# A change to a kernel

A Trainium2 kernel in raw Bass. Each change is traced through the code before it is run; then its result is given, and at the end why.

## The inputs

From the reference program:

~~~python
D_MODEL = 1024
BATCH = 1
SEQ = 256
DEPTH = 2
DEC_BATCH = 8
DEC_SEQ = 8
PAST_LEN = 1024
PAGE_SIZE = 128
HEAD_DIM = 64
N_MIX_HEADS = D_MODEL // HEAD_DIM
A_HEADS = 6
B_HEADS = 5
C_HEADS = N_MIX_HEADS - A_HEADS - B_HEADS
C_DK = 64
C_DV = HEAD_DIM
D_MIX = (A_HEADS + B_HEADS) * HEAD_DIM + C_HEADS * C_DV
D_FF = 2816
MOBA_BLOCK = 256
MOBA_TOPK = 3
MOBA_Q_BLOCK = 16
FOX_Q_BLOCK = 128
HGRN_CHUNK = 64
ROPE_THETA = 10000.0
FOX_BIAS_INIT = 2.0
EPS = 1e-6
NEG_BIG = -1e30
IN_SPLIT_SIZES = (A_HEADS * HEAD_DIM,) * 3 + (B_HEADS * HEAD_DIM,) * 3 + (B_HEADS,) + (C_HEADS * C_DK, C_HEADS * C_DK, C_HEADS * C_DV, C_HEADS * C_DV)
D_IN = sum(IN_SPLIT_SIZES)
kernel_name = 'hymba_moba_fox_hgrn2_macaron_step'
~~~

The reference program's inputs, by name, type and shape:

~~~text
x_prompt: float32 [1, 256, 1024]
x_sample: float32 [8, 8, 1024]
cache_moba_k: float32 [2, 80, 128, 6, 64]
cache_moba_v: float32 [2, 80, 128, 6, 64]
cache_fox_k: float32 [2, 80, 128, 5, 64]
cache_fox_v: float32 [2, 80, 128, 5, 64]
cache_fox_logf: float32 [2, 80, 128, 5]
state_hgrn: float32 [2, 8, 5, 64, 64]
page_table: int32 [8, 8]
norm_ffn1_g: float32 [2, 1024]
ffn1_w_gate: float32 [2, 1024, 2816]
ffn1_w_up: float32 [2, 1024, 2816]
ffn1_w_down: float32 [2, 2816, 1024]
norm_mix_g: float32 [2, 1024]
w_in: float32 [2, 1024, 3397]
fox_f_bias: float32 [2, 5]
hgrn_lb_logits: float32 [2, 320]
hgrn_norm_g: float32 [2, 64]
w_out: float32 [2, 1024, 1024]
norm_ffn2_g: float32 [2, 1024]
ffn2_w_gate: float32 [2, 1024, 2816]
ffn2_w_up: float32 [2, 1024, 2816]
ffn2_w_down: float32 [2, 2816, 1024]
norm_final_g: float32 [1024]
~~~

## The kernel

This version passes the check below. Parts that the changes do not touch are left out, as marked.

~~~python
import itertools
from contextlib import ExitStack
import numpy as np
import concourse.bass as bass
from concourse import mybir
F32 = mybir.dt.float32
F32R = mybir.dt.float32r
I32 = mybir.dt.int32
U32 = mybir.dt.uint32
ALU = mybir.AluOpType
ACT = mybir.ActivationFunctionType
AX = mybir.AxisListType
ds = bass.ds
D, SEQ, DEPTH, DB, DS = 1024, 256, 2, 8, 8
PAST, PAGE = 1024, 128
HD, AH, BH, CH = 64, 6, 5, 5
FF = 2816
NS = DB * DS
NT = SEQ + NS
KT_D = D // 128
FT = FF // 128
NPG = PAST // PAGE
NPOOL = DB * NPG * 5 // 4
BLK = 256
NBLK = PAST // BLK
EPS, NEG = 1e-6, -1e30
# ... lines 27 to 33 stand in the diff
_c = 0
for _n, _w in (("qa", AW), ("ka", AW), ("va", AW), ("qf", BW), ("kf", BW), ("vf", BW), ("ff", BH),
# ... lines 36 to 39 left out
TILES, T = [], {}
for _n in ("qa", "qf", "ka", "kf", "va", "vf", "ic", "ff", "qc", "fc", "gc"):
    T[_n] = len(TILES)
# ... lines 43 to 59 left out
C, _w0 = {}, 0
# ... lines 61 to 67 stand in the diff
def constants():
    c = np.zeros((128, NC_COLS), np.float32)
    def put(name, a):
        o, w = C[name]
        c[:a.shape[0], o:o + w] = a.reshape(a.shape[0], w)
# ... lines 73 to 83 left out
    half = HD // 2
# ... lines 85 to 103 left out
    nm = np.full((NS, DB, DS), NEG)
    for b in range(DB):
        for t in range(DS):
            nm[(k // DS == b) & (k % DS <= t), b, t] = 0.0
# ... lines 108 to 121 stand in the diff
    for L in range(DEPTH):
        order += [(L, "forget"), (L, "new", 0), (L, "new", 1)]
        order += [(L, "keys", 0, u) for u in range(3)]
        order += [(L, "new_turned")]
        for i in range(BLOCKS):
            q, n = divmod(i, NBLK)
# ... lines 128 to 134 stand in the diff
                order += [(L, "end_keys", tt) for tt in range(3)]
            if i == END0 + 2:
                order += [(L, "prompt_state")]
            if i == END0 + 3:
                order += [(L, "states", j) for j in range(3)]
# ... lines 140 to 146 stand in the diff
RING = 3
UNIT = {name: n for n, name in enumerate(ring_units())}
ring_bank = lambda *name: UNIT[name] % RING
# ... lines 150 to 152 left out
    reads, previous, done, last = {}, {}, {}, {}
    for name in ring_units():
        bank, act = ring_bank(*name), read_by_act(name)
# ... lines 156 to 158 left out
        last[bank] = name
    return reads, previous
READS, PREVIOUS = ring_reads()
class Chain:
    def __init__(self, eng, sem):
        self.eng, self.sem, self.base, self.n = eng, sem, 0, 0
    def mark(self, ins):
        self.n += 1
        return ins.then_inc(self.sem, 1)
    def catch_up(self):
        self.eng.wait_ge(self.sem, self.base + self.n)
    def link(self, ins):
        self.mark(ins)
        self.catch_up()
# ... lines 173 to 178 left out
def trunk(nc, a, outs):
    ctx = ExitStack()
    with ctx:
        def sb(name, shape, dt=F32, into=ctx):
            return into.enter_context(nc.sbuf_tensor(name, shape, dt))
        def sem(name):
            return ctx.enter_context(nc.semaphore(name))
        X = sb("X", [128, KT_D * NT + 64])
        xt = lambda k: X[:, k * NT:(k + 1) * NT]
        K = sb("K", [128, NC_COLS])
        cst = lambda name: K[:, C[name][0]:C[name][0] + C[name][1]]
        gains = sb("gains", [128, DEPTH * 24 + 8])
        lbt = sb("lbt", [128, DEPTH, 6])
# ... lines 192 to 204 stand in the diff
        with ExitStack() as r8:
            key_pages = sb("key_pages", [128, 4, 768], F32, r8)
            weight_rows = sb("weight_rows", [ROWS, PAST], F32, r8)
# ... lines 208 to 214 stand in the diff
            wlo.append(sb("wlo1", [128, 8, 256], F32R, r0))
        idle = sb("idle", [128, 2 * 8 * 256])
# ... lines 217 to 219 left out
        value_pages = sb("value_pages", [128, NPG, AW + BW])
# ... lines 221 to 224 left out
        P = sb("P", [128, 32 * NT + 64])
        pt = lambda n: P[:, n * NT:(n + 1) * NT]
        p3 = lambda n: P[:, n * NT:(n + 3) * NT].rearrange("p (j t) -> p j t", j=3)
        tokp = sb("tokp", [128, 2, 5 * 384])
        toks = sb("toks", [128, 5 * 384])
        tok = lambda tt: tokp[:, tt, :] if tt < 2 else toks[:, :]
# ... lines 231 to 235 left out
        end_keys_t = sb("end_keys_t", [128, 3, 384])
# ... lines 237 to 247 stand in the diff
        past_logf = [b[1 + l][0:DB * NPG, 0:PAGE * BH] for l in range(DEPTH)]
        x_rows = [P[:, n * D:(n + 1) * D] for n in range(3)]
# ... lines 250 to 253 left out
        mixed = P[:, T["va"] * NT:(T["va"] + 8) * NT].rearrange("p (j t) -> p j t", j=8)
        V_ = lambda i, j: b[i][:, j * NT:(j + 1) * NT]
        VH = [(0, 0, 0), (0, 1, 1), (1, 0, 2), (1, 1, 3), (2, 0, 3), (2, 1, 4)]
        probs = [idle[:, 384 * n:384 * n + 384] for n in range(4)]
# ... lines 258 to 264 stand in the diff
        a_cross = idle[:, 0:CH * 128].rearrange("p (h t) -> p h t", h=CH)
        PS = ctx.enter_context(nc.psum_tensor("PS", [128, 8, 512], F32))
# ... lines 267 to 277 left out
        vector_step, scalar_step = sem("vector_step"), sem("scalar_step")
# ... lines 279 to 287 left out
        win_ready, win_used = sem("win_ready"), sem("win_used")
        rot_ready, roped = sem("rot_ready"), sem("roped")
        qf_scaled = sem("qf_scaled")
# ... lines 291 to 303 left out
        v_in = [sem(f"v_in{j}") for j in range(NPG)]
        read_act = [sem(f"read_act{j}") for j in range(RING)]
        read_dve = [sem(f"read_dve{j}") for j in range(RING)]
        was_read = lambda *name: ((read_act if read_by_act(name) else read_dve)[ring_bank(*name)], READS[name])
# ... lines 308 to 320 stand in the diff
        block = ctx.enter_context(nc.Block())
# ... lines 322 to 331 left out
        def settle(eng):
            eng.sem_inc(waited, 1)
# ... lines 334 to 445 left out
        def _(pool):
# ... lines 447 to 452 left out
                    bass.IndirectOffsetOnAxis(ap=page_column[:, 1 + l:2 + l].bitcast(U32), axis=0)).then_inc(past_logf_in, 16)
# ... lines 454 to 468 stand in the diff
            def hi(s, use, nk=8):
                act.wait_ge(raw_in[s], (use + 1) * 32)
                act.wait_ge(w_free[s], use + 1)
                act.activation(whi[s][:, 0:nk, :], raw[s][:, 0:nk, :], ACT.Copy).then_inc(hi_done[s], 1)
            def norm(w):
                ch.link(act.activation(junk[:, :], cst("eps"), ACT.Sqrt))
                act.wait_ge(ms_ready, w + 1)
                act.activation(rstd[:, :], PS[:, 7, 0:NT], ACT.Sqrt, bias=cst("eps"), scale=1.0 / D).then_inc(rms_ready, 1)
# ... lines 477 to 530 left out
            for L in range(DEPTH):
# ... lines 532 to 551 left out
                for j in range(3):
                    act.activation(b[0][:, j * NT:(j + 1) * NT], b[3][:, j * NT:(j + 1) * NT], ACT.Ln,
                                   bias=lbt[:, L, j:j + 1], scale=lbt[:, L, 3 + j:4 + j]).then_inc(rec_logf_ready, 1)
                for n in range(1, 15, 2):
# ... lines 556 to 558 left out
                    act.activation(tok(tt)[0:r, g * 384:(g + 1) * 384], PS[0:r, 4 + n % 4, 0:384], ACT.Copy).then_inc(rows_copied_act, 1)
                def copy_keys(i, u):
                    bank = ring_bank(L, "keys", i, u)
                    act.wait_ge(keys_turned, (L * BLOCKS + i) * 3 + u + 1)
# ... lines 563 to 585 stand in the diff
                        c0, c1 = ((0, 128), (128, 384))[t]
                        act.activation(probs[h % 4][:, c0:c1], probs[h % 4][:, c0:c1], ACT.Exp,
                                       bias=prob_stats[:, 4 * (h % 4) + t:4 * (h % 4) + t + 1],
                                       accum_out=prob_stats[:, 16 + 4 * (h % 4) + t:17 + 4 * (h % 4) + t]).then_inc(prompt_exp_ready, 1)
                def copy_probs(n):
                    act.wait_ge(prompt_probs_turned, L * NH + n + 1)
                    if n >= 2:
                        act.wait_ge(prompt_out_ready, L * NH + n - 1)
                    act.activation(probs_t[n % 2], PS[:, 6, 0:384], ACT.Copy).then_inc(prompt_probs_copied, 1)
# ... lines 595 to 621 left out
                def prompt_out_hi():
                    act.wait_ge(mixed_ready, L + 1)
                    act.wait_ge(prompt_out_copied, L * 6 + 6)
                    act.activation(oh[:, :, 0:SEQ], mixed[:, :, 0:SEQ], ACT.Copy).then_inc(out_hi_ready, 1)
                copy_keys(0, 0)
                copy_keys(0, 2)
                for i in range(BLOCKS):
                    q, n = divmod(i, NBLK)
                    if i == END0 + 5:
                        rec_rstd()
# ... lines 632 to 639 stand in the diff
                        copy_probs(i - 3)
# ... lines 641 to 648 left out
                    if i == END0 + 7:
# ... lines 650 to 656 stand in the diff
                act.wait_ge(outputs_copied, (L + 1) * DB)
                act.activation(oh[:, :, SEQ:NT], mixed[:, :, SEQ:NT], ACT.Copy).then_inc(out_hi_ready, 1)
# ... lines 659 to 668 left out
        def _(dve):
# ... lines 670 to 672 left out
            def give(s, n=1):
                dve.sem_inc(s, n)
# ... lines 675 to 774 left out
            def later_pages():
# ... lines 776 to 779 left out
                for pg in range(NPG - 2, -1, -1):
                    link(dve.tensor_tensor(l4(later)[:, :, pg:pg + 1], l4(later)[:, :, pg + 1:pg + 2], l4(lft)[:, :, pg + 1:pg + 2], ALU.add))
                give(later_pages_ready)
# ... lines 783 to 799 stand in the diff
                norm(L * 3 + 1)
                dve.wait_ge(rstd_ready, L * 3 + 2)
                settle(dve)
                def projected(i, more):
                    u = L * USES + OFF["win"] + i
                    for c in range(2):
                        for j in range(2):
                            n = 2 * c + j
                            tile_done(dve, j, win_ready, L * 16 + 2 * i + c, c, u)
# ... lines 809 to 815 stand in the diff
                settle(dve)
# ... lines 817 to 819 left out
                dve.wait_ge(win_used, L * 32 + 36)
# ... lines 821 to 840 left out
                dve.tensor_tensor_scan(ncn[:, 0:NT], cst("reset")[0:BH, :], pt(T["ff"])[0:BH, :], 0.0, ALU.mult, ALU.subtract).then_inc(lf_ready, 1)
                for n in range(0, 15, 2):
# ... lines 843 to 845 left out
                    dve.tensor_copy(tok(tt)[0:r, g * 384:(g + 1) * 384], PS[0:r, 4 + n % 4, 0:384]).then_inc(rows_copied_dve, 1)
                bank = ring_bank(L, "forget")
# ... lines 848 to 872 stand in the diff
                    bank = ring_bank(L, "keys", i, u)
                    dve.wait_ge(keys_turned, (L * BLOCKS + i) * 3 + u + 1)
                    if L * BLOCKS + i >= 2:
                        dve.wait_ge(block_scores_done, L * BLOCKS + i - 1)
# ... lines 877 to 890 stand in the diff
                give(new_scores_masked)
                copy_keys(0, 1)
                bank = ring_bank(L, "new_turned")
# ... lines 894 to 929 stand in the diff
                    dve.wait_ge(value_sums_ready, Q + 1)
                    if Q:
                        dve.wait_ge(outputs_turned, Q)
                    dve.tensor_scalar(out_rows, PS[0:ROWS, bank, 0:256], row_stats[:, 1:2], None, ALU.mult).then_inc(read_dve[bank], 1)
# ... lines 934 to 950 stand in the diff
                q3, g3, k3 = p3(T["qc"]), p3(T["gc"]), p3(T["fc"])
# ... lines 952 to 1188 left out
        def _(te):
# ... lines 1190 to 1256 left out
            def turn_past():
# ... lines 1258 to 1262 left out
            def sum_past():
                te.wait_ge(later_pages_ready, 1)
# ... lines 1265 to 1277 stand in the diff
                def project(i, first):
                    for s in range(2):
                        chunk(s, L * USES + OFF["win"] + i)
                        for j in range(2):
                            te.wait_ge(win_used, L * 32 + i * 4 + 2 * s + j + 1)
                            dense(PS[:, 2 * s + j, 0:NT], s, slice(128 * j, 128 * j + 128), (xh, xl),
                                  [(k, k, ALLR) for k in range(KT_D)], True, True,
                                  (xl_ready, (L * 3 + 1) * KT_D) if first and s == 0 and j == 0 else None).then_inc(w_free[s] if j else win_ready, 1)
# ... lines 1286 to 1292 stand in the diff
                settle(te)
                with te.Fori(1 + len(extra), WIN) as i:
                    project(i, False)
                te.wait_ge(win_used, L * 32 + 36)
                for n in range(6):
                    if n >= 2:
                        te.wait_ge(roped, L * 6 + n - 1)
                    te.matmul(PS[:, 4 + n % 2, 0:NT], cst("perm"), pt(ROPED[n]), start=True, stop=True).then_inc(rot_ready, 1)
                te.wait_ge(roped, L * 6 + 6)
                for n in range(15):
# ... lines 1303 to 1306 left out
                    for j in range(3):
                        at = (t0 + j) * NT + tt * 128
                        last = te.transpose(PS[:, 4 + n % 4, 128 * j:128 * j + 128], P[:, at:at + 128], ident)
                    last.then_inc(rows_turned, 1)
                def ring(*name):
                    if PREVIOUS[name]:
                        te.wait_ge(*was_read(*PREVIOUS[name]))
                    settle(te)
                    return ring_bank(*name)
                te.wait_ge(lf_ready, L + 1)
                bank = ring(L, "forget")
                for tt in range(3):
                    at = T["ff"] * NT + tt * 128
# ... lines 1320 to 1331 stand in the diff
                    for j in range(4):
                        a_, pr = divmod(4 * u + j, 6)
# ... lines 1334 to 1342 stand in the diff
                te.wait_ge(new_scores_masked, L + 1)
                for b_ in range(DB):
                    last = te.transpose(PS[0:ROWS, bank, 64 * b_:64 * b_ + 64], newb[:, b_, :], ident[0:NS, 0:NS])
                last.then_inc(new_scores_turned, 1)
                def block_scores(i):
                    q, n = divmod(i, NBLK)
# ... lines 1349 to 1394 stand in the diff
                    for m in range(2):
# ... lines 1396 to 1604 left out
def kernel(**inputs):
# ... lines 1606 to 1613 left out
    outs = {n: nc.dram_tensor("out_" + n, s, F32, kind="ExternalOutput").ap() for n, s in OUTS}
# ... lines 1615 to 1617 left out
~~~

## The check

Each version is built for the chip and then run in the instruction-level simulator with its race detector on. The run must end, and the outputs must be finite and agree with the reference within bounds. A version can fail by a data race, a semaphore race, a deadlock, NaN or inf, wrong values, a read of memory that it has not written, or a refusal by the build. The simulator fills memory that was never written with NaN and refuses most reads of bytes that still belong to an earlier tile.

## Change 1, to the kernel above

~~~diff
--- before.py
+++ after.py
@@ -27,7 +27,7 @@
 SCALE = HD ** -0.5
 AW, BW = AH * HD, BH * HD
 NH = AH + BH
-ROWS = NH * DS
+ROWS = 112
 LEVELS = 7
 _THIRD = [0, 128, 192]
 _col = {}
@@ -61,7 +61,7 @@
 for _n, _w in (("ident", 128), ("ones", 128), ("blk", 128), ("perm", 128), ("cos", NT), ("sin", NT),
                ("causal", 384), ("lmask", (LEVELS + 1) * 128), ("reset", NT), ("newmask", DB * DS),
                ("later", 128), ("seqof", DB), ("place", NBLK),
-               ("hsel", 64), ("rowsel", DEPTH * DB), ("eps", 1)):
+               ("bsel", 64), ("eps", 1)):
     C[_n] = (_w0, _w)
     _w0 += _w
 NC_COLS = _w0
@@ -108,14 +108,17 @@
     put("newmask", nm)
     put("later", (i[:, None] > i[None, :]).astype(np.float32))
     put("seqof", (k[:, None] // DS == np.arange(DB)[None, :]).astype(np.float32))
-    r = np.arange(DEPTH * BH * DB)
-    put("hsel", ((32 + np.arange(64))[None, :] // DS == AH + (r[:, None] // DB) % BH).astype(np.float32))
-    q = np.arange(DEPTH * DB)
-    put("rowsel", ((r[:, None] // (BH * DB) == q[None, :] // DB) & (r[:, None] % DB == q[None, :] % DB)).astype(np.float32))
+    bsel = np.zeros((128, 2, 32))
+    for e, (g, at) in enumerate(((0, 0), (0, 8), (1, 0), (1, 8), (0, 16))):
+        bsel[64 + e, g, at:at + DS] = 1.0
+    put("bsel", bsel)
     put("eps", np.full((128, 1), EPS))
     put("place", np.tile(2.0 ** np.arange(NBLK), (128, 1)))
     return c
-GROUPS = ((0, 256), (256, 256), (512, 192))
+GROUP_TILES = ((1, 0), (2, 0), (3, 5), (4, 5))
+GROUP_ROWS = (32, 32, 32, 16)
+GROUP_PAIR = (128, 256, 384, 512)
+GROUP_REST = ((0, 128), (64, 192), (640, 128))
 BLOCKS = DB * NBLK
 def ring_units():
     order = []
@@ -128,7 +131,7 @@
             if i + 1 < BLOCKS:
                 order += [(L, "keys", i + 1, u) for u in range(3)]
             if q >= 1:
-                order += {0: [], 1: [(L, "weights", q - 1, 0), (L, "weights", q - 1, 1)], 2: [(L, "values", q - 1)], 3: [(L, "out", q - 1)]}[n]
+                order += {0: [], 1: [(L, "weights", q - 1, u) for u in range(3)], 2: [(L, "values", q - 1)], 3: [(L, "out", q - 1)]}[n]
             if i == LEVEL0:
                 order += [(L, "sample", 0)]
             if i == END0:
@@ -140,7 +143,7 @@
             if i == END0 + 4:
                 order += [(L, "squares", j) for j in range(3)]
         q = DB - 1
-        order += [(L, "weights", q, 0), (L, "weights", q, 1), (L, "values", q), (L, "out", q)]
+        order += [(L, "weights", q, u) for u in range(3)] + [(L, "values", q), (L, "out", q)]
     return order
 LEVEL0 = 14
 END0 = LEVEL0 + 9
@@ -192,13 +195,11 @@
         gh = sb("gh", [128, DEPTH])
         fb = sb("fb", [BH, DEPTH])
         pages = sb("pages", [1, DB * NPG], I32)
-        brow = sb("brow", [DEPTH * BH * DB, PAST])
-        qz = sb("qz", [128, DB, 6, 32])
+        past = sb("past", [128, DEPTH * BH * DB * NPG])
+        qz = sb("qz", [128, DB, 8, 32])
         ncn = sb("ncn", [BH, NT + 64])
         tokn = sb("tokn", [NS, BH])
         junk = sb("junk", [128, 1])
-        with ExitStack() as r7:
-            sel = sb("sel", [DEPTH * BH * DB, DB, 64], F32, r7)
         sqsum = sb("sqsum", [128, NT])
         rstd = sb("rstd", [128, NT])
         tmp = [sb(f"tmp{j}", [128, NT]) for j in range(4)]
@@ -208,7 +209,7 @@
         raw = [sb(f"raw{s}", [128, 8, 256]) for s in range(2)]
         with ExitStack() as r9:
             keys_t = [sb(f"keys_t{n}", [128, 12, 128], F32, r9) for n in range(2)]
-            weight_cols = sb("weight_cols", [128, 9, 96], F32, r9)
+            weight_cols = sb("weight_cols", [128, 9, ROWS], F32, r9)
         whi, wlo = [sb("whi0", [128, 8, 256], F32R)], [sb("wlo0", [128, 8, 256], F32R)]
         with ExitStack() as r0:
             whi.append(sb("whi1", [128, 8, 256], F32R, r0))
@@ -237,11 +238,11 @@
         states = sb("states", [128, 3, DB, 64])
         new_row_all = sb("new_row_all", [ROWS, DB, NS])
         gate_bias = sb("gate_bias", [ROWS, NBLK + 1])
-        gate_sums = sb("gate_sums", [48, 4, NBLK])
-        block_max = sb("block_max", [ROWS, DB, NBLK + 1])
+        gate_sums = sb("gate_sums", [64, 4, NBLK])
+        minus_max = sb("minus_max", [ROWS, DB, NBLK + 1])
         masked_max = sb("masked_max", [ROWS, NBLK + 1])
-        exp_bias = sb("exp_bias", [ROWS, NBLK + 1])
-        exp_sums = sb("exp_sums", [ROWS, NBLK + 1])
+        factors = sb("factors", [ROWS, NBLK + 1])
+        exp_sums = sb("exp_sums", [ROWS, DB, NBLK + 1])
         row_stats = sb("row_stats", [ROWS, 2])
         gain_rows = b[4][:, 0:128]
         page_column = b[0][0:DB * NPG, 0:1 + DEPTH].bitcast(I32)
@@ -258,7 +259,9 @@
         probs_t = [idle[:, 384 * n:384 * n + 384] for n in range(4, 6)]
         prob_stats = idle[:, 2304:2352]
         out_rows = idle[0:ROWS, 3640:3896]
-        new_weights = idle[0:ROWS, 3896:3960]
+        scaled = [tokp[0:ROWS, n // 2, 768 * (n % 2):768 * (n % 2) + 256] for n in range(NBLK)]
+        new_scaled = toks[0:ROWS, 0:NS]
+        past_of = past[:, :].rearrange("p (l h b g) -> p l b g h", l=DEPTH, h=BH, b=DB)
         newb = weight_rows[0:NS, 0:DB * ROWS].rearrange("p (b c) -> p b c", b=DB)
         spread_values = [x[0:NS, 0:512] for x in (b[0], P[:, T["qc"] * NT:], P[:, T["fc"] * NT:], b[3], b[2])]
         a_blocks = idle[:, 2352:2352 + CH * 256].rearrange("p (h t) -> p h t", h=CH)
@@ -308,13 +311,15 @@
         pads_cleared, decode_queries_ready, sample_sums_taken = (sem(n) for n in ("pads_cleared", "decode_queries_ready", "sample_sums_taken"))
         forget_turned, new_scores_ready, new_scores_masked, new_scores_turned = (
             sem(n) for n in ("forget_turned", "new_scores_ready", "new_scores_masked", "new_scores_turned"))
-        keys_turned, block_scores_done, block_scores_read, exp_bias_ready, weights_ready = (
-            sem(n) for n in ("keys_turned", "block_scores_done", "block_scores_read", "exp_bias_ready", "weights_ready"))
+        keys_turned, block_scores_done, block_max_ready, row_max_ready, weights_ready = (
+            sem(n) for n in ("keys_turned", "block_scores_done", "block_max_ready", "row_max_ready", "weights_ready"))
+        past_in, new_max_ready, new_weights_ready, factors_ready, weights_scaled = (
+            sem(n) for n in ("past_in", "new_max_ready", "new_weights_ready", "factors_ready", "weights_scaled"))
         weights_turned, values_used, value_sums_ready, outputs_scaled, outputs_turned, outputs_copied = (
             sem(n) for n in ("weights_turned", "values_used", "value_sums_ready", "outputs_scaled", "outputs_turned", "outputs_copied"))
         x_turned, gains_turned, gains_ready, past_logf_turned, past_sums_ready, later_pages_ready = (
             sem(n) for n in ("x_turned", "gains_turned", "gains_ready", "past_logf_turned", "past_sums_ready", "later_pages_ready"))
-        past_sums_copied, past_sums_turned = sem("past_sums_copied"), sem("past_sums_turned")
+        past_sums_copied = sem("past_sums_copied")
         out_hi_ready, out_lo_ready = sem("out_hi_ready"), sem("out_lo_ready")
         y_turned, y_copied, f_out = sem("y_turned"), sem("y_copied"), sem("y_out")
         out_tok, out_st = sem("out_tok"), sem("out_state")
@@ -454,15 +459,49 @@
             pool.wait_ge(page_table_in, 16)
             vmv = a["cache_moba_v"].rearrange("l n p h d -> p (l n) (h d)")
             vfv = a["cache_fox_v"].rearrange("l n p h d -> p (l n) (h d)")
+            pool.wait_ge(past_sums_copied, 1)
             for L in range(DEPTH):
-                pool.wait_ge(win_used, L * 32 + 36)
-                settle(pool)
-                for q in range(DB):
+                def add_past(i):
+                    q, n = divmod(i, NBLK)
+                    if i < 2:
+                        pool.wait_ge(pads_cleared, L + 1)
+                    else:
+                        pool.wait_ge(keys_turned, 3 * (L * BLOCKS + i - 1))
+                    pg = 2 * (n % 2)
+                    pool.tensor_copy(key_pages[:, pg:pg + 2, AW + BW:AW + BW + BH], past_of[:, L, q, 2 * n:2 * n + 2, :]).then_inc(past_in, 1)
+                def load_values(q):
                     for pg in range(NPG):
                         pool.wait_ge(values_used, (L * DB + q) * NPG + pg + 1)
                         page = pool.value_load(pages[0:1, q * NPG + pg:q * NPG + pg + 1], min_val=0, max_val=NPOOL - 1)
                         pool.dma_start(value_pages[:, pg, 0:AW], vmv[:, ds(page + L * NPOOL, 1), :].rearrange("p a c -> p (a c)")).then_inc(v_in[pg], 16)
                         pool.dma_start(value_pages[:, pg, AW:AW + BW], vfv[:, ds(page + L * NPOOL, 1), :].rearrange("p a c -> p (a c)")).then_inc(v_in[pg], 16)
+                def scale_weights(q):
+                    Q = L * DB + q
+                    if q == 0:
+                        pool.wait_ge(out_tok, (L + 1) * 160)
+                    pool.wait_ge(factors_ready, Q + 1)
+                    pool.wait_ge(weights_ready, (Q + 1) * NBLK)
+                    if Q:
+                        pool.wait_ge(weights_turned, 3 * Q)
+                    for n in range(NBLK):
+                        pool.tensor_scalar(scaled[n], weight_rows[:, 256 * n:256 * n + 256], factors[:, n:n + 1], None, ALU.mult).then_inc(weights_scaled, 1)
+                    pool.wait_ge(new_weights_ready, Q + 1)
+                    pool.tensor_scalar(new_scaled, new_row_all[:, q, :], factors[:, NBLK:NBLK + 1], None, ALU.mult).then_inc(weights_scaled, 1)
+                pool.wait_ge(win_used, L * 32 + 36)
+                settle(pool)
+                add_past(0)
+                add_past(1)
+                load_values(0)
+                add_past(2)
+                for i in range(BLOCKS):
+                    q, n = divmod(i, NBLK)
+                    if i + 3 < BLOCKS:
+                        add_past(i + 3)
+                    if n == 0 and q >= 1:
+                        scale_weights(q - 1)
+                    if n == 2 and q >= 1:
+                        load_values(q)
+                scale_weights(DB - 1)
         @block.scalar
         def _(act):
             ch = Chain(act, scalar_step)
@@ -563,23 +602,34 @@
                     if L * BLOCKS + i >= 2:
                         act.wait_ge(block_scores_done, L * BLOCKS + i - 1)
                     act.activation(keys_t[i % 2][:, 4 * u:4 * u + 4, :], PS[:, bank, :].rearrange("p (j c) -> p j c", j=4), ACT.Copy).then_inc(read_act[bank], 1)
-                def weights(q):
+                def block_exp(i):
+                    q, n = divmod(i, NBLK)
                     Q = L * DB + q
-                    act.wait_ge(exp_bias_ready, Q + 1)
+                    if i == 0:
+                        act.wait_ge(new_scores_turned, L + 1)
+                    act.wait_ge(block_max_ready, Q * NBLK + n + 1)
                     if Q:
-                        act.wait_ge(weights_turned, 2 * Q)
-                    for n in (0, 2, 1, 3):
-                        act.activation(weight_rows[:, 256 * n:256 * n + 256], PS[0:ROWS, 3 + n % 2, 256 * (n // 2):256 * (n // 2) + 256], ACT.Exp,
-                                       bias=exp_bias[:, n:n + 1], accum_out=exp_sums[:, n:n + 1]).then_inc(weights_ready, 1)
-                    act.activation(new_weights, new_row_all[:, q, :], ACT.Exp, bias=exp_bias[:, NBLK:NBLK + 1],
-                                   accum_out=exp_sums[:, NBLK:NBLK + 1]).then_inc(weights_ready, 1)
+                        act.wait_ge(weights_scaled, 5 * (Q - 1) + n + 1)
+                    act.activation(weight_rows[:, 256 * n:256 * n + 256], PS[0:ROWS, 3 + n % 2, 256 * (n // 2):256 * (n // 2) + 256], ACT.Exp,
+                                   bias=minus_max[:, q, n:n + 1], accum_out=exp_sums[:, q, n:n + 1]).then_inc(weights_ready, 1)
+                def new_exp(q):
+                    if q == 0:
+                        act.wait_ge(new_max_ready, L + 1)
+                    act.activation(new_row_all[:, q, :], new_row_all[:, q, :], ACT.Exp, bias=minus_max[:, q, NBLK:NBLK + 1],
+                                   accum_out=exp_sums[:, q, NBLK:NBLK + 1]).then_inc(new_weights_ready, 1)
+                def block_factors(q):
+                    Q = L * DB + q
+                    act.wait_ge(row_max_ready, Q + 1)
+                    if Q:
+                        act.wait_ge(weights_scaled, 5 * Q)
+                    act.activation(factors[:, :], masked_max[:, :], ACT.Exp, bias=row_stats[:, 0:1]).then_inc(factors_ready, 1)
                 def copy_weights(q):
                     Q = L * DB + q
                     bank = ring_bank(L, "weights", q, 0)
-                    act.wait_ge(weights_turned, 2 * Q + 1)
+                    act.wait_ge(weights_turned, 3 * Q + 1)
                     if Q:
                         act.wait_ge(value_sums_ready, Q)
-                    act.activation(weight_cols[:, 0:5, 0:ROWS], PS[:, bank, 0:440].rearrange("p (g c) -> p g c", g=5), ACT.Copy).then_inc(read_act[bank], 1)
+                    act.activation(weight_cols[:, 0:4, :], PS[:, bank, 0:4 * ROWS].rearrange("p (g c) -> p g c", g=4), ACT.Copy).then_inc(read_act[bank], 1)
                 def prompt_exp(h):
                     for t in range(2):
                         act.wait_ge(prompt_max_ready, L * 2 * NH + 2 * h + t + 1)
@@ -632,8 +682,12 @@
                     if i + 1 < BLOCKS:
                         copy_keys(i + 1, 0)
                         copy_keys(i + 1, 2)
+                    if i >= 1:
+                        block_exp(i - 1)
                     if n == 0 and q >= 1:
-                        weights(q - 1)
+                        block_factors(q - 1)
+                    if n == 2:
+                        new_exp(q)
                     if 1 <= i <= NH:
                         prompt_exp(i - 1)
                     if 3 <= i <= NH + 2:
@@ -650,7 +704,8 @@
                         prompt_out_hi()
                     if n == 1 and q >= 1:
                         copy_weights(q - 1)
-                weights(DB - 1)
+                block_exp(BLOCKS - 1)
+                block_factors(DB - 1)
                 copy_weights(DB - 1)
                 act.wait_ge(block_scores_done, (L + 1) * BLOCKS)
                 hi(0, L * USES + OFF["wout"], 5)
@@ -783,17 +838,17 @@
             def past_sums():
                 for l in range(DEPTH):
                     dve.wait_ge(past_sums_ready, l + 1)
-                    link(dve.tensor_copy(tok(2)[:, l * 320:(l + 1) * 320], PS[:, 6 + l, 0:320]))
+                    link(dve.tensor_copy(past[:, l * 320:(l + 1) * 320], PS[:, 6 + l, 0:320]))
                 give(past_sums_copied)
-            def past_rows():
-                dve.wait_ge(past_sums_turned, 1)
-                link(dve.tensor_copy(brow[:, :].rearrange("p (a c) -> p a c", a=2), PS[0:DEPTH * BH * DB, 4:6, :]))
             def lower_bounds():
                 dve.wait_ge(small_in, 16 * SMALL)
                 dve.tensor_tensor(lbt[:, 1, 0:3], lbt[:, 1, 0:3], lbt[:, 0, 0:3], ALU.subtract).then_inc(lb_diff, 1)
                 dve.wait_ge(lb_diff, 1)
                 link(dve.memset(lbt[:, 0, 0:3], 0.0))
             dve.wait_ge(tables_in, 16)
+            link(dve.memset(qz[:, :, :, :], 0.0))
+            link(dve.tensor_copy(qz[64:128, :, 5:8:2, :],
+                                 cst("bsel")[64:128, :].rearrange("p (o a c) -> p o a c", o=1, a=2).to_broadcast([64, DB, 2, 32])))
             for L in range(DEPTH):
                 ffn(0, L, (xh, xl))
                 lo(1, L * USES + OFF["win"])
@@ -809,7 +864,7 @@
                             dve.tensor_tensor(P[:, ds(i * (4 * NT) + n * NT, NT)], PS[:, n, 0:NT], rstd[:, :], ALU.mult).then_inc(win_used, 1)
                         if more:
                             lo(c, u + 1)
-                extra = (later_pages, past_sums, past_rows, lower_bounds) if L == 0 else ()
+                extra = (later_pages, past_sums, lower_bounds) if L == 0 else ()
                 for i, piece in enumerate(extra):
                     projected(i, True)
                     piece()
@@ -848,25 +903,21 @@
                 dve.wait_ge(forget_turned, L + 1)
                 dve.tensor_copy(tokf[:, :, :], PS[:, bank, 0:24].rearrange("p (t c) -> p t c", t=3)[:, :, 0:BH]).then_inc(rows_copied_dve, 1)
                 dve.tensor_copy(tokn[:, :], PS[0:NS, bank, 24:24 + BH]).then_inc(read_dve[bank], 1)
-                ch.mark(dve.memset(qz[:, :, :, :], 0.0))
-                ch.mark(dve.memset(weight_cols[:, :, ROWS:96], 0.0))
-                n = DEPTH * BH * DB
-                ch.mark(dve.tensor_tensor(sel[:, :, :], cst("hsel")[0:n, :].rearrange("p (o c) -> p o c", o=1).to_broadcast([n, DB, 64]),
-                                          cst("rowsel")[0:n, L * DB:(L + 1) * DB].rearrange("p (b o) -> p b o", o=1).to_broadcast([n, DB, 64]), ALU.mult))
+                dve.wait_ge(qf_scaled, L + 1)
+                queries = P[:, 0:6 * NT].rearrange("p (j t) -> p j t", j=6)[:, :, SEQ:NT].rearrange("p j (b t) -> p j b t", t=DS)
+                half = slice(0, 64), slice(64, 128)
+                turned = lambda r, j0, at: qz[r, :, j0, at:at + DS].rearrange("p b j t -> p j b t")
+                ch.mark(dve.tensor_copy(turned(half[0], slice(0, 8, 2), 0), queries[half[0], 1:5]))
+                ch.mark(dve.tensor_copy(turned(half[1], slice(0, 8, 2), 8), queries[half[1], 1:5]))
+                ch.mark(dve.tensor_copy(turned(half[0], slice(1, 6, 4), 16), queries[half[0], 0:6:5]))
+                ch.mark(dve.tensor_copy(turned(half[1], slice(3, 4), 16), queries[half[1], 0:1]))
+                nm = cst("newmask")[0:NS, :].rearrange("p (b o t) -> p b o t", b=DB, o=1)
+                ch.mark(dve.tensor_copy(newb[:, :, :].rearrange("p b (h t) -> p b h t", t=DS), nm.to_broadcast([NS, DB, ROWS // DS, DS])))
+                dve.wait_ge(*was_read(L, "forget"))
                 ch.catch_up()
-                dve.wait_ge(qf_scaled, L + 1)
-                for odd in range(2):
-                    for hf in range(2):
-                        r = slice(64 * hf, 64 * hf + 64)
-                        n = 2 if odd and hf else 3
-                        src = P[r, 0:6 * NT].rearrange("p (j t) -> p j t", j=6)[:, odd:odd + 2 * n - 1:2, SEQ:NT].rearrange("p j (b t) -> p j b t", t=DS)
-                        dst = qz[r, :, odd:odd + 2 * n - 1:2, 16 * odd + 8 * hf:16 * odd + 8 * hf + 8].rearrange("p b j t -> p j b t")
-                        ch.mark(dve.tensor_copy(dst, src))
-                nm = cst("newmask")[0:NS, :].rearrange("p (b o t) -> p b o t", b=DB, o=1)
-                ch.mark(dve.tensor_copy(newb[:, :, 0:8 * AH].rearrange("p b (h t) -> p b h t", t=DS), nm.to_broadcast([NS, DB, AH, DS])))
-                dve.wait_ge(*was_read(L, "forget"))
-                ch.mark(dve.tensor_tensor(newb[:, :, 8 * AH:].rearrange("p b (h t) -> p b h t", t=DS), nm.to_broadcast([NS, DB, BH, DS]),
-                                          tokn[:, :].rearrange("p (a h o) -> p a h o", a=1, o=1).to_broadcast([NS, DB, BH, DS]), ALU.add))
+                for h, n, row in ((0, 2, 64), (4, 1, 80), (2, 2, 96)):
+                    v = newb[:, :, row:row + 8 * n].rearrange("p b (h t) -> p b h t", t=DS)
+                    ch.mark(dve.tensor_tensor(v, v, tokn[:, h:h + n].rearrange("p (a h o) -> p a h o", a=1, o=1).to_broadcast([NS, DB, n, DS]), ALU.add))
                 ch.catch_up()
                 give(decode_queries_ready)
                 def copy_keys(i, u):
@@ -877,14 +928,14 @@
                     dve.tensor_copy(keys_t[i % 2][:, 4 * u:4 * u + 4, :], PS[:, bank, :].rearrange("p (j c) -> p j c", j=4)).then_inc(read_dve[bank], 1)
                 bank = ring_bank(L, "new", 0)
                 dve.wait_ge(new_scores_ready, L * 2 + 1)
-                nbv = newb[:, :, 0:64].rearrange("p b (j c) -> p j b c", j=4)
+                nbv = newb[:, :, :].rearrange("p b (j c) -> p b j c", c=16)[:, :, 0:7:2, :].rearrange("p b j c -> p j b c")
                 dve.tensor_tensor(nbv, nbv, PS[0:NS, bank, :].rearrange("p (j b c) -> p j b c", j=4, b=DB), ALU.add).then_inc(read_dve[bank], 1)
                 bank = ring_bank(L, "new", 1)
                 dve.wait_ge(new_scores_ready, L * 2 + 2)
-                nbv = newb[:, :, 64:80]
-                ch.mark(dve.tensor_tensor(nbv, nbv, PS[0:NS, bank, 0:128].rearrange("p (b c) -> p b c", b=DB), ALU.add))
+                nbv = newb[:, :, 16:80].rearrange("p b (j c) -> p b j c", j=2)[:, :, :, 0:8]
+                ch.mark(dve.tensor_tensor(nbv, nbv, PS[0:NS, bank, 0:128].rearrange("p (b j c) -> p b j c", b=DB, j=2), ALU.add))
                 nbv = newb[:, :, 80:88]
-                dve.tensor_tensor(nbv, nbv, PS[0:NS, bank, 128:256].rearrange("p (b c) -> p b c", b=DB)[:, :, 0:8], ALU.add).then_inc(read_dve[bank], 1)
+                dve.tensor_tensor(nbv, nbv, PS[0:NS, bank, 128:192].rearrange("p (b c) -> p b c", b=DB), ALU.add).then_inc(read_dve[bank], 1)
                 dve.wait_ge(*was_read(L, "new", 1))
                 dve.wait_ge(*was_read(L, "new", 0))
                 ch.catch_up()
@@ -894,36 +945,40 @@
                 dve.wait_ge(new_scores_turned, L + 1)
                 dve.tensor_copy(new_row_all[:, :, :], PS[0:ROWS, bank, :].rearrange("p (b c) -> p b c", b=DB)).then_inc(read_dve[bank], 1)
                 dve.wait_ge(*was_read(L, "new_turned"))
-                link(dve.tensor_reduce(block_max[:, :, NBLK], new_row_all[:, :, :], AX.X, ALU.max))
+                link(dve.tensor_reduce(minus_max[:, :, NBLK], new_row_all[:, :, :], AX.X, ALU.max, negate=True))
+                give(new_max_ready)
                 def block_stats(i):
                     q, n = divmod(i, NBLK)
                     dve.wait_ge(block_scores_done, L * BLOCKS + i + 1)
                     c = PS[0:ROWS, 3 + n % 2, 256 * (n // 2):256 * (n // 2) + 256]
-                    ch.mark(dve.tensor_reduce(gate_sums[:, 0, n:n + 1], c[0:48], AX.X, ALU.add))
-                    dve.tensor_reduce(block_max[:, q, n:n + 1], c, AX.X, ALU.max).then_inc(block_scores_read, 1)
+                    dve.tensor_reduce(minus_max[:, q, n:n + 1], c, AX.X, ALU.max, negate=True).then_inc(block_max_ready, 1)
+                    ch.mark(dve.tensor_reduce(gate_sums[:, 0, n:n + 1], c[0:64], AX.X, ALU.add))
                 def gates(q):
-                    dve.wait_ge(block_scores_read, (L * DB + q) * NBLK + NBLK)
+                    dve.wait_ge(block_max_ready, (L * DB + q) * NBLK + NBLK)
                     ch.catch_up()
                     link(dve.tensor_reduce(gate_sums[:, 1, 0:1], gate_sums[:, 0, :], AX.X, ALU.min))
-                    link(dve.scalar_tensor_tensor(gate_sums[:, 2, :], gate_sums[:, 0, :], gate_sums[:, 1, 0:1], cst("place")[0:48, :], ALU.is_equal, ALU.mult))
+                    link(dve.scalar_tensor_tensor(gate_sums[:, 2, :], gate_sums[:, 0, :], gate_sums[:, 1, 0:1], cst("place")[0:64, :], ALU.is_equal, ALU.mult))
                     link(dve.tensor_reduce(gate_sums[:, 3, 0:1], gate_sums[:, 2, :], AX.X, ALU.max))
-                    link(dve.tensor_scalar(gate_bias[0:48, 0:NBLK], gate_sums[:, 2, :], gate_sums[:, 3, 0:1], NEG, ALU.is_equal, ALU.mult))
-                    link(dve.tensor_tensor(masked_max[:, :], block_max[:, q, :], gate_bias[:, :], ALU.add))
-                    link(dve.tensor_reduce(row_stats[:, 0:1], masked_max[:, :], AX.X, ALU.max, negate=True))
-                    dve.tensor_scalar(exp_bias[:, :], gate_bias[:, :], row_stats[:, 0:1], None, ALU.add).then_inc(exp_bias_ready, 1)
+                    link(dve.tensor_scalar(gate_bias[0:64, 0:NBLK], gate_sums[:, 2, :], gate_sums[:, 3, 0:1], NEG, ALU.is_equal, ALU.mult))
+                    link(dve.tensor_tensor(masked_max[:, :], gate_bias[:, :], minus_max[:, q, :], ALU.subtract))
+                    dve.tensor_reduce(row_stats[:, 0:1], masked_max[:, :], AX.X, ALU.max, negate=True).then_inc(row_max_ready, 1)
                 def norms(q):
-                    dve.wait_ge(weights_ready, (L * DB + q) * 5 + 5)
-                    link(dve.tensor_reduce(row_stats[:, 1:2], exp_sums[:, :], AX.X, ALU.add))
+                    dve.wait_ge(factors_ready, L * DB + q + 1)
+                    dve.wait_ge(weights_ready, (L * DB + q + 1) * NBLK)
+                    dve.wait_ge(new_weights_ready, L * DB + q + 1)
+                    link(dve.tensor_tensor(exp_sums[:, q, :], exp_sums[:, q, :], factors[:, :], ALU.mult))
+                    link(dve.tensor_reduce(row_stats[:, 1:2], exp_sums[:, q, :], AX.X, ALU.add))
                     link(dve.reciprocal(row_stats[:, 1:2], row_stats[:, 1:2]))
                 def copy_weights(q):
                     Q = L * DB + q
                     bank = ring_bank(L, "weights", q, 1)
-                    dve.wait_ge(weights_turned, 2 * Q + 2)
+                    dve.wait_ge(weights_turned, 3 * Q + 2)
                     if Q:
                         dve.wait_ge(value_sums_ready, Q)
-                    ch.mark(dve.tensor_copy(weight_cols[:, 5:8, 0:ROWS], PS[:, bank, 0:264].rearrange("p (g c) -> p g c", g=3)))
-                    ch.catch_up()
-                    dve.tensor_copy(weight_cols[0:NS, 8, 0:ROWS], PS[0:NS, bank, 264:352]).then_inc(read_dve[bank], 1)
+                    dve.tensor_copy(weight_cols[:, 4:8, :], PS[:, bank, 0:4 * ROWS].rearrange("p (g c) -> p g c", g=4)).then_inc(read_dve[bank], 1)
+                    bank = ring_bank(L, "weights", q, 2)
+                    dve.wait_ge(weights_turned, 3 * Q + 3)
+                    dve.tensor_copy(weight_cols[0:NS, 8, :], PS[0:NS, bank, 0:ROWS]).then_inc(read_dve[bank], 1)
                 def scale_outputs(q):
                     Q = L * DB + q
                     bank = ring_bank(L, "values", q)
@@ -934,17 +989,13 @@
                 def copy_outputs(q):
                     bank = ring_bank(L, "out", q)
                     dve.wait_ge(outputs_turned, L * DB + q + 1)
-                    for odd in range(2):
-                        for hf in range(2):
-                            r = slice(64 * hf, 64 * hf + 64)
-                            n = 2 if odd and hf else 3
-                            c = 88 * odd + 16 * odd + 8 * hf
-                            src = PS[r, bank, c:c + 32 * n].rearrange("p (j c) -> p j c", c=32)[:, :, 0:8]
-                            ins = dve.tensor_copy(mixed[r, odd:odd + 2 * n - 1:2, SEQ + DS * q:SEQ + DS * q + DS], src)
-                            if odd and hf:
-                                ins.then_inc(read_dve[bank], 1)
-                            else:
-                                ch.mark(ins)
+                    cols = slice(SEQ + DS * q, SEQ + DS * q + DS)
+                    half = slice(0, 64), slice(64, 128)
+                    every = lambda r, c, n, w: PS[r, bank, c:c + n * w].rearrange("p (j c) -> p j c", c=w)[:, :, 0:DS]
+                    ch.mark(dve.tensor_copy(mixed[half[0], 1:5, cols], every(half[0], 0, 4, 32)))
+                    ch.mark(dve.tensor_copy(mixed[half[1], 1:5, cols], every(half[1], 8, 4, 32)))
+                    ch.mark(dve.tensor_copy(mixed[half[0], 0:6:5, cols], every(half[0], ROWS + 16, 2, 64)))
+                    dve.tensor_copy(mixed[half[1], 0, cols], PS[half[1], bank, ROWS + 48:ROWS + 56]).then_inc(read_dve[bank], 1)
                     dve.wait_ge(*was_read(L, "out", q))
                     ch.catch_up()
                     give(outputs_copied)
@@ -1265,13 +1316,6 @@
                 for l in range(DEPTH):
                     te.matmul(PS[:, 6 + l, 0:320], cst("later"), tok(0)[:, l * 320:(l + 1) * 320], start=True, stop=False)
                     te.matmul(PS[:, 6 + l, 0:320], cst("ones"), tok(1)[:, l * 320:(l + 1) * 320], start=False, stop=True).then_inc(past_sums_ready, 1)
-            def turn_past_sums():
-                te.wait_ge(past_sums_copied, 1)
-                n = DEPTH * BH * DB
-                for g in range(NPG):
-                    last = te.transpose(PS[0:n, 4 + g // 4, 128 * (g % 4):128 * (g % 4) + 128],
-                                        tok(2)[:, 0:640].rearrange("p (r g) -> p g r", g=NPG)[:, g, :], ident)
-                last.then_inc(past_sums_turned, 1)
             te.wait_ge(tables_in, 16)
             for L in range(DEPTH):
                 ffn(0, L)
@@ -1286,7 +1330,7 @@
                             if first and s == 0 and j == 0:
                                 norm(L * 3 + 1)
                 project(0, True)
-                extra = (turn_past, sum_past, turn_past_sums) if L == 0 else ()
+                extra = (turn_past, sum_past) if L == 0 else ()
                 for i, piece in enumerate(extra):
                     piece()
                     project(i + 1, False)
@@ -1320,12 +1364,14 @@
                     te.transpose(PS[:, bank, 8 * tt:8 * tt + BH], P[0:BH, at:at + 128], ident[0:BH, 0:BH])
                 te.transpose(PS[:, bank, 24:24 + BH], ncn[:, SEQ:SEQ + 128], ident[0:BH, 0:BH]).then_inc(forget_turned, 1)
                 te.wait_ge(decode_queries_ready, L + 1)
-                for u, pairs in enumerate(((0, 1, 2, 3), (4, 5))):
-                    bank = ring(L, "new", u)
-                    for n, pr in enumerate(pairs):
-                        last = te.matmul(PS[0:NS, bank, 128 * n:128 * n + 128], pt(T["ka"] + pr)[:, SEQ:NT],
-                                         qz[:, :, pr, 16 * (pr % 2):16 * (pr % 2) + 16], start=True, stop=True)
-                    last.then_inc(new_scores_ready, 1)
+                new_keys = lambda pr: pt(T["ka"] + pr)[:, SEQ:NT]
+                bank = ring(L, "new", 0)
+                for g in range(4):
+                    last = te.matmul(PS[0:NS, bank, 128 * g:128 * g + 128], new_keys(g + 1), qz[:, :, 2 * g, 0:16], start=True, stop=True)
+                last.then_inc(new_scores_ready, 1)
+                bank = ring(L, "new", 1)
+                te.matmul(PS[0:NS, bank, 0:128], new_keys(0), qz[:, :, 1:4:2, 16:24], start=True, stop=True)
+                te.matmul(PS[0:NS, bank, 128:192], new_keys(5)[0:64], qz[0:64, :, 5, 16:24], start=True, stop=True).then_inc(new_scores_ready, 1)
                 def turn_keys(i, u):
                     q, n = divmod(i, NBLK)
                     bank = ring(L, "keys", i, u)
@@ -1334,9 +1380,10 @@
                         pg = 2 * n + a_
                         if j == 0 or pr == 0:
                             te.wait_ge(k_in[pg % 4], ((L * DB + q) * 2 + pg // 4) * 32 + 32)
+                        if u == 0 and j == 0:
+                            te.wait_ge(past_in, L * BLOCKS + i + 1)
                         last = te.transpose(PS[:, bank, 128 * j:128 * j + 128], key_pages[:, pg % 4, 128 * pr:128 * pr + 128], ident)
                     last.then_inc(keys_turned, 1)
-                te.wait_ge(pads_cleared, L + 1)
                 for u in range(3):
                     turn_keys(0, u)
                 bank = ring(L, "new_turned")
@@ -1349,46 +1396,46 @@
                     Q = L * DB + q
                     for u in range(3):
                         te.wait_ge(*was_read(L, "keys", i, u))
-                    if n < 2:
-                        if Q:
-                            te.wait_ge(weights_ready, 5 * Q - 3 + 2 * n)
-                    else:
-                        te.wait_ge(block_scores_read, L * BLOCKS + i - 1)
+                    if L * BLOCKS + i >= 2:
+                        te.wait_ge(weights_ready, L * BLOCKS + i - 1)
                     settle(te)
-                    o = [PS[32 * g:32 * g + 32, 3 + n % 2, 256 * (n // 2):256 * (n // 2) + 256] for g in range(3)]
-                    for g in (1, 2):
-                        te.matmul(o[g], sel[:, q, 32 * g - 32:32 * g], brow[:, 256 * n:256 * n + 256], start=True, stop=False)
+                    o = [PS[32 * g:32 * g + w, 3 + n % 2, 256 * (n // 2):256 * (n // 2) + 256] for g, w in enumerate(GROUP_ROWS)]
                     k = keys_t[i % 2][:, :, :].rearrange("p (a j) c -> p j a c", a=2)
                     for m in range(2):
-                        for g in range(3):
-                            last = te.matmul(o[g], qz[:, q, 2 * g + m, :], k[:, 2 * g + m, :, :], start=g == 0 and m == 0, stop=m == 1)
+                        for g, w in enumerate(GROUP_ROWS):
+                            last = te.matmul(o[g], qz[:, q, 2 * g + m, 0:w], k[:, GROUP_TILES[g][m], :, :], start=m == 0, stop=m == 1)
                     last.then_inc(block_scores_done, 1)
                 def turn_weights(q):
-                    te.wait_ge(weights_ready, (L * DB + q) * 5 + 5)
-                    bank = ring(L, "weights", q, 0)
-                    for g in range(5):
-                        last = te.transpose(PS[:, bank, ROWS * g:ROWS * g + ROWS], weight_rows[:, 128 * g:128 * g + 128], ident[0:ROWS, 0:ROWS])
-                    last.then_inc(weights_turned, 1)
-                    bank = ring(L, "weights", q, 1)
-                    for g in range(3):
-                        te.transpose(PS[:, bank, ROWS * g:ROWS * g + ROWS], weight_rows[:, 128 * g + 640:128 * g + 768], ident[0:ROWS, 0:ROWS])
-                    te.transpose(PS[0:NS, bank, 264:352], new_weights, ident[0:ROWS, 0:ROWS]).then_inc(weights_turned, 1)
+                    Q = L * DB + q
+                    for u in range(2):
+                        te.wait_ge(weights_scaled, 5 * Q + 2 * u + 2)
+                        bank = ring(L, "weights", q, u)
+                        for g in range(4):
+                            c = 128 * (g % 2)
+                            last = te.transpose(PS[:, bank, ROWS * g:ROWS * g + ROWS], scaled[2 * u + g // 2][:, c:c + 128], ident[0:ROWS, 0:ROWS])
+                        last.then_inc(weights_turned, 1)
+                    te.wait_ge(weights_scaled, 5 * Q + 5)
+                    bank = ring(L, "weights", q, 2)
+                    te.transpose(PS[0:NS, bank, 0:ROWS], new_scaled, ident[0:ROWS, 0:ROWS]).then_inc(weights_turned, 1)
                 def values(q):
                     Q = L * DB + q
-                    for u in range(2):
+                    for u in range(3):
                         te.wait_ge(*was_read(L, "weights", q, u))
                     bank = ring(L, "values", q)
-                    o = [PS[32 * g:32 * g + 32, bank, 0:w] for g, (c, w) in enumerate(GROUPS)]
+                    groups = [slice(32 * g, 32 * g + w) for g, w in enumerate(GROUP_ROWS)]
                     for pg in range(NPG):
                         te.wait_ge(v_in[pg], Q * 32 + 32)
-                        for g, (c, w) in enumerate(GROUPS):
-                            last = te.matmul(o[g], weight_cols[:, pg, 32 * g:32 * g + 32], value_pages[:, pg, c:c + w], start=pg == 0, stop=False, skip_group_check=True)
+                        for g, c in enumerate(GROUP_PAIR):
+                            te.matmul(PS[groups[g], bank, 0:128], weight_cols[:, pg, groups[g]], value_pages[:, pg, c:c + 128], start=pg == 0, stop=False, skip_group_check=True)
+                        for g, (c, to) in enumerate(GROUP_REST):
+                            last = te.matmul(PS[groups[g], bank, to:to + 64], weight_cols[:, pg, groups[g]], value_pages[:, pg, c:c + 64], start=pg == 0, stop=False, skip_group_check=True)
                         last.then_inc(values_used, 1)
-                    p, v = [weight_cols[0:NS, NPG, 32 * g:32 * g + 32] for g in range(3)], toks[0:NS, :]
-                    te.matmul(o[0], p[0], v[:, 384:640], start=False, stop=True, skip_group_check=True)
-                    te.matmul(o[1][:, 0:128], p[1], v[:, 640:768], start=False, stop=True, skip_group_check=True)
-                    te.matmul(o[2], p[2], v[:, 3 * 384 + 128:3 * 384 + 320], start=False, stop=True, skip_group_check=True)
-                    te.matmul(o[1][:, 128:256], p[1], v[:, 3 * 384:3 * 384 + 128], start=False, stop=True, skip_group_check=True).then_inc(value_sums_ready, 1)
+                    new_value = lambda c: toks[0:NS, c + (384 if c < AW else 3 * 384 - AW):]
+                    for g, c in enumerate(GROUP_PAIR):
+                        te.matmul(PS[groups[g], bank, 0:128], weight_cols[0:NS, NPG, groups[g]], new_value(c)[:, 0:128], start=False, stop=True, skip_group_check=True)
+                    for g, (c, to) in enumerate(GROUP_REST):
+                        last = te.matmul(PS[groups[g], bank, to:to + 64], weight_cols[0:NS, NPG, groups[g]], new_value(c)[:, 0:64], start=False, stop=True, skip_group_check=True)
+                    last.then_inc(value_sums_ready, 1)
                 def turn_outputs(q):
                     te.wait_ge(*was_read(L, "values", q))
                     bank = ring(L, "out", q)
~~~

### Trace

1. Hunks, in order.
- `ROWS` 88 to 112.
- Constants `hsel`, `rowsel` replaced by `bsel` (64 columns; ones on partitions 64..68).
- `GROUP_TILES`, `GROUP_ROWS`, `GROUP_PAIR`, `GROUP_REST` replace `GROUPS`.
- Ring order: three "weights" units per sequence instead of two.
- SBUF: `past` [128, 640] for `brow`, `qz` 8 slots, `sel` gone, `weight_cols` [128, 9, 112], `gate_sums` 64 rows, `minus_max`, `factors`, `exp_sums` per sequence.
- Aliases: `scaled` in `tokp`, `new_scaled` in `toks[0:112, 0:64]`, view `past_of`.
- Semaphores: `block_max_ready`, `row_max_ready`, `past_in`, `new_max_ready`, `new_weights_ready`, `factors_ready`, `weights_scaled`.
- Pool: `add_past` into `key_pages[..., 704:709]`, `load_values`, `scale_weights`.
- ScalarE: `block_exp`, `new_exp`, `block_factors`, `copy_weights` of 448 columns.
- VectorE: `past_sums` into `past`, `qz` set up once, new query layout, `block_stats`, `gates`, `norms`, `copy_weights`, `copy_outputs`.
- TensorE: `turn_past_sums` removed, new-score matmuls, wait on `past_in`, four groups in `block_scores`, `turn_weights`, `values`.

2. Flags in `values`, trip pg = 0. All matmuls go to one ring bank, each with `start=pg == 0`.
- Pair loop: g=0 partitions 0..31, g=1 32..63, g=2 64..95, g=3 96..111, all columns 0:128.
- Rest loop over `GROUP_REST = ((0, 128), (64, 192), (640, 128))`: g=0 partitions 0..31, columns 128:192; g=1 partitions 32..63, columns 192:256; g=2 partitions 64..95, columns 128:192. The line reads `te.matmul(PS[groups[g], bank, to:to + 64], ..., start=pg == 0, stop=False, skip_group_check=True)`.
Question: do two groups with a first matmul each share a bank and a quadrant? They do, in quadrants 0, 1 and 2. The Trainium skill, page "PSUM — Partial Sum Buffer", states that a `first_mm` matmul clears the written-bits of the whole 2 KiB bank on the quadrants it writes, that a later matmul without the flag overwrites where the bit is clear, and that no error is raised. After pg = 0 the bits of columns 0:128 are therefore clear on partitions 0..95; only quadrant 3 keeps them.

3. Trips pg = 1..7 and the tail. At pg = 1 the pair matmuls have `start=False`, find the bits clear on quadrants 0..2 and overwrite the page-0 partial sum with the page-1 product. Trips 2..7 and the `new_value` matmuls accumulate. Columns 0:128 of groups 0, 1, 2 end as the sum over pages 1..7 plus the new rows. These columns carry value columns 128:256, 256:384 and 384:512, that is heads 2..5 of the first kind and heads 0, 1 of the second. The divisor in `norms` still sums all of `exp_sums[:, q, :]`, page 0 included. The removed code had one matmul per quadrant at pg = 0. `skip_group_check=True` turns off the group check by its name, and the simulator follows the written-bits. The sums are finite and lack 128 of the past keys, on every schedule, first at L = 0, q = 0. The remaining steps look for a failure met earlier.

4. Unwritten PSUM under `scale_outputs`, which reads `PS[0:ROWS, bank, 0:256]`. `values` leaves columns 192:256 of quadrants 0 and 2, 128:192 of quadrant 1 and 128:256 of partitions 96..111 untouched. Each ring bank 0..2 was filled on all 128 partitions and 512 columns by `turn_keys(0, u)`, so the bytes are written, and finite. `copy_outputs` picks columns `ROWS + 16`, `ROWS + 80` on the low half (rows 16..23 and 80..87, columns 128:192) and `ROWS + 48` on the high half (rows 48..55, columns 192:256), which are exactly the rest groups.

5. `add_past` against the key transposes. Trip i=0 writes slots 0:2, i=1 slots 2:4, after `pads_cleared >= L + 1`. Trip i=2 rewrites slots 0:2 after `keys_turned >= 3`, which is block 0 fully turned. At L=1, i=31 the wait is 3·62 = 186, block 61 of blocks 0..63, two before 63. TensorE reads after `past_in >= L * BLOCKS + i + 1`. The dropped `te.wait_ge(pads_cleared, ...)` is carried through Pool and `past_in`. `past` is read after `past_sums_copied`, given after linked copies. Columns 704..708 are rows 64..68 of tile 5, where `bsel` puts its ones in slots 5 and 7; heads 0, 1, 4 meet rows 64, 72, 80 and heads 2, 3 rows 96, 104, the same rows as `((0, 2, 64), (4, 1, 80), (2, 2, 96))`.

6. Scores banks 3 and 4. `block_scores(i)` writes bank `3 + n % 2` after `weights_ready >= i - 1`, so `block_exp(i - 2)` has left that bank. VectorE reads the bank twice: the max increments `block_max_ready`, then the sum over `c[0:64]` follows with only a chain mark. `block_exp` waits on `block_max_ready` alone, so it can read quadrants 0 and 1 of the bank beside that sum, two reads from two engines. The page cited in step 2 counts that as a collision on the chip. The rewrite of the bank at block i+2 waits on `read_dve` of `copy_keys(i + 2, 1)`; the VectorE loop that places it against `block_stats(i)` is left out. This stays a possible race, dependent on timing.

7. `weight_rows` and `scaled`. `block_exp` for (Q, n) waits `weights_scaled >= 5(Q-1) + n + 1`: Q=1, n=0 gives 1, n=3 gives 4, the Pool reads of those columns. At i=0 it waits `new_scores_turned`, which frees the alias `newb`. Pool writes `scaled` after `out_tok >= (L+1)·160` and `weights_turned >= 3Q`. `scaled` covers columns 0:256 and 768:1024 of `tokp`; the readers of `tokp` in the prompt part are left out. `new_scaled` is columns 0:64 of `toks`, while `new_value` starts at column 384.

8. Cycle test around q=1. Pool at i=4 runs `add_past(7)` (needs `keys_turned >= 18`, block 5 turned), then `scale_weights(0)`. Turning block 5 needs ring banks read by `copy_keys(4, ·)`, issued at ScalarE trip 3, ahead of `block_factors(0)` at trip 4. `block_exp(4)` at trip 5 needs `weights_scaled >= 1`, which Pool gives by then. `load_values(1)` at i=6 waits on `values(0)`, and `add_past(9)` precedes it, needing block 7 turned; the ring order puts keys 7 before "values" 0. No cycle shows in the printed lines.

9. `factors`, `row_stats`, finiteness. `block_factors(Q)` waits `weights_scaled >= 5Q`; `gates` rewrites `masked_max` a sequence after `norms` waited on `factors_ready`. Pad rows have zero queries, scores 0, and exponentials of arguments at most 0. A gated block gives exp(-1e30) = 0. The writer of `gate_bias[64:112]` is left out.

10. Operands and space. Group 3 writes PSUM from partition 96, a listed column tile. Transposes fill 448 of 512 columns. Pool touches SBUF only, single-input, from partition 0. `newb` needs 896 of 1024 columns. Space falls: `brow` 4096 B and `sel` 2048 B go, `past` adds 2560 B, `qz` 2048 B, the rest under 1 KiB.

11. Weighing. The bank read in step 6 is a possible race, with its closing lines partly left out. The lost page-0 sum of steps 2 and 3 is certain on every schedule and silent. The run should end with finite decode outputs that miss an eighth or more of the value sum in eight of eleven heads, so the forecast is wrong values.

Verdict before the run: it gives wrong values (chance of passing: 4 in 100).

### Result

The version failed with a data race.

~~~text
PsumBankConflict: PSUM bank conflict (core 0): Activation READ(PS) and the earlier DVE READ(PS) both use PSUM bank 3, partitions 0-31, and nothing orders them: the earlier instruction is DVE instruction #333 and engine Activation is only synchronized with DVE instructions through #332.
Prior Instruction I-8338 : DVE TensorReduce out=[dt.float32@gate_sums_set:[[16, 64], [1, 1]]] in=[dt.float32@PS_set+1536:[[4096, 64], [1, 256]]] op=AluOpType.add axis=AxisListType.X  update:S[vector_step]++1
Current Instruction I-6447 : ACT Activation wait:S[block_max_ready]>=1 out=[dt.float32@weight_rows_set:[[1024, 112], [1, 256]], dt.float32@exp_sums_set:[[40, 112], [1, 1]]] in=[dt.float32@PS_set+1536:[[4096, 112], [1, 256]], dt.float32@minus_max_set:[[40, 112], [1, 1]], 1, 0] func=ActivationFunctionType.Exp  update:S[weights_ready]++1
~~~

## Trying a fix

Step 6 found this race: DVE #333, the `gate_sums` reduction, follows #332, whose `block_max_ready` count of 1 releases Activation to read bank 3. The sum must precede that count. Steps 2 and 3 found the second fault mended here: `GROUP_REST` restarts open groups in `values`.

~~~diff
--- before.py
+++ after.py
@@ -952,6 +952,6 @@
                     dve.wait_ge(block_scores_done, L * BLOCKS + i + 1)
                     c = PS[0:ROWS, 3 + n % 2, 256 * (n // 2):256 * (n // 2) + 256]
+                    ch.mark(dve.tensor_reduce(gate_sums[:, 0, n:n + 1], c[0:64], AX.X, ALU.add))
                     dve.tensor_reduce(minus_max[:, q, n:n + 1], c, AX.X, ALU.max, negate=True).then_inc(block_max_ready, 1)
-                    ch.mark(dve.tensor_reduce(gate_sums[:, 0, n:n + 1], c[0:64], AX.X, ALU.add))
                 def gates(q):
                     dve.wait_ge(block_max_ready, (L * DB + q) * NBLK + NBLK)
@@ -1429,5 +1429,5 @@
                             te.matmul(PS[groups[g], bank, 0:128], weight_cols[:, pg, groups[g]], value_pages[:, pg, c:c + 128], start=pg == 0, stop=False, skip_group_check=True)
                         for g, (c, to) in enumerate(GROUP_REST):
-                            last = te.matmul(PS[groups[g], bank, to:to + 64], weight_cols[:, pg, groups[g]], value_pages[:, pg, c:c + 64], start=pg == 0, stop=False, skip_group_check=True)
+                            last = te.matmul(PS[groups[g], bank, to:to + 64], weight_cols[:, pg, groups[g]], value_pages[:, pg, c:c + 64], start=False, stop=False, skip_group_check=True)
                         last.then_inc(values_used, 1)
                     new_value = lambda c: toks[0:NS, c + (384 if c < AW else 3 * 384 - AW):]
~~~

The maximum, whose completion gives the count, now comes last of the two VectorE reads, so `block_exp` follows both. In `values` the pair matmul at page 0 clears the bits of its whole bank and quadrant; the rest matmul then overwrites its own clear columns and leaves the pair's bits set. No count changes. The main risk is a further fault in left-out lines, such as how `read_by_act` treats the third weights unit or who last reads `tokp`. Chance of passing: 77 in 100.

The patched version passed the check.

The run confirms that the two hunks together pass; it was not a run on a chip. The first hunk cures the fault: the count now follows the last VectorE read of the scores bank. What it gives up is a start of `block_exp` between the two reductions, which the bank rule forbids. No run tested the `start=False` hunk alone, so its need rests on the written-bits rule of step 2.

## Why change 1 failed

The deciding rule comes from the Trainium skill, page "PSUM — Partial Sum Buffer": two engines that access one bank and quadrant at the same time collide, read against read included, with status 1004 and mostly wrong data for the readers. A chip would meet this whenever the two reads overlap (not run).

In the earlier kernel the Exp waited on `exp_bias_ready`, raised in `gates` after `ch.catch_up()` had covered the sums.

The trace in hindsight. Step 6 found the pair, then closed with "This stays a possible race, dependent on timing". It assumed that the reads must overlap in time to be reported. The message objects to missing order alone: "nothing orders them". No wait in `block_exp` counts the sum, so only an indirect order through the omitted VectorE loop could have closed the gap.

Step 11 ranked the wrong values first, yet `block_exp(0)` precedes `values(0)`, and outputs are compared only after the run ends.

The double `start=pg == 0` of steps 2 and 3 follows from the PSUM page and is absent from the patched version; its effect was not seen in a run. Step 11 miscounts it: "eight of eleven heads" should be six, as step 3 lists. "An eighth or more" also fails for gated heads whose dropped block is block 0, and is unsupported for the others, because the softmax weights are unequal.

Step 10 is false on space: `sel` was allocated in the stack `r7`, which closes before `sqsum` is allocated, so its 2048 B were already shared and removing it frees nothing. The 4096 B of `brow` go while `past` and `qz` add 4608 B, so space grows, and the patched version shows that it still fits.

To carry over. When a change lets ScalarE read a PSUM bank on a semaphore from VectorE, check that the count it waits for is given by the last VectorE access to that bank and quadrant that must precede the read, VectorE's reads included, or by a later VectorE compute instruction, or that another wait or an explicit drain orders the two. An unordered pair of this kind stops a run under the race detector before any wrong value is compared.
